# A change to a kernel

A Trainium2 kernel in raw Bass. Each change is traced through the code before it is run; then its result is given, and at the end why.

## The inputs

From the reference program:

~~~python
D_MODEL = 2048
BATCH = 1
SEQ = 256
DEPTH = 1
CHUNK = 64
N_MIXERS = 2
N_RWKV = (DEPTH + N_MIXERS - 1) // N_MIXERS
N_MAMBA = DEPTH // N_MIXERS
RWKV_HEAD = 64
RWKV_HEADS = D_MODEL // RWKV_HEAD
LORA_DECAY = 96
LORA_ICLR = 96
LORA_VALUE = 64
LORA_GATE = 256
GN_EPS = 64e-5
SSM_INNER = 2 * D_MODEL
SSM_HEAD = 64
SSM_HEADS = SSM_INNER // SSM_HEAD
SSM_GROUPS = 8
SSM_HPG = SSM_HEADS // SSM_GROUPS
SSM_STATE = 128
SSM_CONV = 4
SSM_BC = SSM_GROUPS * SSM_STATE
SSM_CONV_DIM = SSM_INNER + 2 * SSM_BC
SSM_PROJ = SSM_INNER + SSM_CONV_DIM + SSM_HEADS
FFN_HIDDEN = 5504
FFN_CONV = 3
RMS_EPS = 1e-6
N_MOD = 6
ATTN_WIDTH = D_MODEL // 2
HEAD_DIM = 64
N_Q_HEADS = ATTN_WIDTH // HEAD_DIM
N_KV_HEADS = 2
GROUP = N_Q_HEADS // N_KV_HEADS
KV_WIDTH = N_KV_HEADS * HEAD_DIM
WINDOW = 128
BLOCK = 128
RNN_WIDTH = D_MODEL - ATTN_WIDTH
RNN_HEAD_DIM = 128
N_RNN_HEADS = RNN_WIDTH // RNN_HEAD_DIM
MIX_WIDTH = ATTN_WIDTH + RNN_WIDTH
D_FF = 4 * D_MODEL
EPS = 1e-6
def setup_inputs(seed=0):
    out = dict(first_inputs(seed))
    for name, value in second_inputs(seed + 1).items():
        if name != "x":
            out[name + "_2"] = value
    return out
def setup_inputs(seed=0):
    import zlib
    import numpy as np
    out = dict(_drawn_inputs(seed))
    spreads = {}
    factors = {'rwkv_w1': 3.418,
     'rwkv_w2': 3.391,
     'rwkv_a0': 2.79,
     'rwkv_ln_b': 8.0,
     'ffn_conv_b': 8.0,
     'rnn_lb_logits_2': 8.0,
     'rnn_norm_gain_2': 2.827,
     'attn_sinks_2': 2.728,
     'attn_out_gain_2': 3.177}
    for name, (base, spread) in spreads.items():
        noise = np.random.default_rng([zlib.crc32(name.encode()), seed]).standard_normal(out[name].shape)
        drawn = base * np.exp(spread * noise) if base else spread * noise
        out[name] = jnp.asarray(drawn.astype(out[name].dtype))
    for name, factor in factors.items():
        out[name] = (out[name] * factor).astype(out[name].dtype)
    return out
~~~

## The kernel

This version passes the check below. Parts that the changes do not touch are left out, as marked.

~~~python
from contextlib import ExitStack
import numpy as np
import concourse.bass as bass
from concourse import mybir
ALU = mybir.AluOpType
ACT = mybir.ActivationFunctionType
AX = mybir.AxisListType.X
F32 = mybir.dt.float32
FR = mybir.dt.float32r
U32 = mybir.dt.uint32
P = 128
T = 256
# ... lines 13 to 15 left out
NF = FFN // P
PROJ = 5376
NP_ = PROJ // P
DFF = 8192
# ... lines 20 to 25 stand in the diff
ADA_BANK = (2, 3, 2) + (7,) * 9
ROW_BANKS = ((0, 1), (4, 7))
EARLY = 32
MASKED = 5
VEC_FIELDS = [
    ("c", 16), ("ada_b", 96), ("ada_table", 96), ("norm_mix_pre", 16), ("norm_mix_post", 16),
    ("norm_ffn_pre", 16), ("norm_ffn_post", 16), ("rwkv_mu", 96), ("rwkv_w0", 16), ("rwkv_a0", 16),
    ("rwkv_k_k", 16), ("rwkv_k_a", 16), ("rwkv_r_k", 16), ("rwkv_ln_w", 16), ("rwkv_ln_b", 16),
# ... lines 34 to 37 left out
CST_FIELDS = [("ident", 128), ("ones", 128), ("blk", 128), ("gmask", 128), ("lmask", 384), ("istack", 64),
# ... lines 39 to 51 left out
class Steps:
    def __init__(self, sem, names):
        self.sem, self.n = sem, len(names)
        self.place = {name: i + 1 for i, name in enumerate(names)}
    def __call__(self, b, name):
        return self.sem, b * self.n + self.place[name]
# ... lines 58 to 72 left out
def two_blocks(nc, A):
    ctx = ExitStack()
    with ctx:
        def sem(name):
            return ctx.enter_context(nc.semaphore("s_" + name))
# ... lines 78 to 129 left out
        for tiles in p_groups:
            runs = []
            for tile in tiles:
                if runs and tile == sum(runs[-1]):
                    runs[-1] = (runs[-1][0], runs[-1][1] + 1)
                else:
                    runs.append((tile, 1))
            segs.append(runs)
# ... lines 138 to 140 left out
        for q in range(4):
            segs = [[(i, 4)] for i in range(16 * q, 16 * q + 16, 4)]
            f1 = plan_gemm(A["w_up_2"][0], segs, list(range(ND)))
            g_m.append((f1, plan_gemm(A["w_down_2"][0], quads, list(range(16 * q, 16 * q + 16)))))
        stream = []
        for piece in range(4):
            stream += plan_ada(piece)
        stream[30:30] = flat(g_r)[1:2]
        stream[28:28] = flat(g_r)[0:1]
        rest = [x for piece in range(4, 12) for x in plan_ada(piece)]
# ... lines 151 to 160 stand in the diff
                for ci, c in enumerate(chunks):
                    stream += [c] + ([rest.pop(0)] if rest and ci > 1 else [])
        stream += flat(g_p)
        end_p = len(stream)
        stream += flat(g_o2)
        for f1, f2 in g_m:
            stream += flat(f1) + flat(f2)
        end_m = len(stream)
        place = {c["number"]: i for i, c in enumerate(stream) if c["kind"] == "w"}
# ... lines 170 to 186 left out
        s_ada, s_adamm, s_mod = sem("ada"), sem("adamm"), sem("mod")
        s_bar = sem("bar")
        s_sc, s_bt, s_ga, s_gb = sem("sc"), sem("bt"), sem("ga"), sem("gb")
        s_sq, s_sp, s_sqmm, s_rt, s_rst = sem("sq"), sem("sp"), sem("sqmm"), sem("rt"), sem("rst")
# ... lines 191 to 193 left out
        s_rs, s_xn, s_pm, s_pg, s_um = sem("rs"), sem("xn"), sem("pm"), sem("pg"), sem("um")
# ... lines 195 to 201 left out
        s_ps, s_at = sem("ps"), sem("at")
        s_out, s_pn = sem("out"), sem("pn")
        aP = Steps(sem("aP"), "z a n bt0 bt1 g0 g1 g2 g3 bb bv".split())
        aA = Steps(sem("aA"), "kk sq s1 a1 lg pp pm cu rs kp0 bkt0 bkt1 uv1".split())
# ... lines 206 to 212 stand in the diff
        tA = Steps(sem("tA"), [f"q{lv}" for lv in range(6)])
        sP = Steps(sem("sP"), "u0 t0 s0 y0 u1 t1 s1 y1 u2 t2 s2 y2 u3 t3 y3".split())
        sA = Steps(sem("sA"), "r0 r1 r2 r3 y1".split())
        sV = Steps(sem("sV"), "u0 stt0 sd0 st0 u1 stt1 sd1 st1 u2 stt2 sd2 u3".split())
        halves_of = [f"L{n}_{i}" for n in range(8) for i in range(2)]
        gP = Steps(sem("gP"), "d0 d1 L0_0 L0_1 it0 it1".split() + halves_of[2:]
                   + "o0 o1 n0 o2 n1 o3 n2 n3 b0 b1 b2 b3".split())
        gA = Steps(sem("gA"), "lb f q g cq1 ck1 it0 it1".split()
                   + [f"{x}{n}" for n in range(2, 7) for x in ("cq", "ck")] + "L5_0 L5_1 cq7 ck7".split()
                   + "L6_0 L6_1 L7_0 L7_1 sq0 sq1 sq2 sq3 rt".split())
        gV = Steps(sem("gV"), "lb0 lb2 lb3 lbr lb4 lb5 ff ky fq e1 d0 d1 q1 k1".split()
                   + [x for n in range(MASKED) for x in (f"L{n}_0", f"L{n}_1", f"e{n + 2}", f"q{n + 2}", f"k{n + 2}")]
                   + "q7 k7 og0 og1 og2 og3 rs rc fin0 fin1 fin2 fin3".split())
        hP = Steps(sem("hP"), "sc tr av".split())
        hA = Steps(sem("hA"), "ex pr pt".split())
# ... lines 228 to 233 stand in the diff
        for gm in [g_r, g_k, g_v, g_o] + [x for p in g_f for x in p] + [g_p, g_o2] + [x for p in g_m for x in p]:
            for g, chunks in enumerate(gm.groups):
                for ch in chunks:
# ... lines 237 to 242 left out
        V = sb(ctx, "V", [P, NVEC])
        C = sb(ctx, "C", [P, NCST])
        MOD = sb(ctx, "MOD", [P, 96])
        BT = sb(ctx, "BT", [P, 96])
# ... lines 247 to 249 left out
        OMKA = GB
        RST = sb(ctx, "RST", [P, T])
        MX = sb(ctx, "MX", [P, 4, T])
        XX = sb(ctx, "XX", [P, 4, T])
# ... lines 254 to 256 left out
        banks = [pair_wt[:, 0, :], pair_wt[:, 1, :], pair_q[:, 0, :], pair_q[:, 1, :]]
# ... lines 258 to 295 left out
        sets = [{n: sb(st_s, f"{n}{q}", shape) for n, shape in (
# ... lines 297 to 303 left out
        Y1s = [MX[:, 2 * q:2 * q + 2, :].rearrange("p i t -> p (i t)") for q in range(2)]
        Y2 = XX[:, 0:2, :].rearrange("p i t -> p (i t)")
# ... lines 306 to 349 left out
        def vec(name, j=0, n=None):
            at, size = VOFF[name]
            return V[:, at + j:at + j + (size - j if n is None else n)]
# ... lines 353 to 355 left out
        ident, ones, blk = cst("ident"), cst("ones"), cst("blk")
# ... lines 357 to 459 left out
        READER = {"z": (aA, "s1"), "a": (aA, "a1"), "n": (aV, "max"), "bt0": (aA, "bkt0"),
                  "bt1": (aA, "bkt1"), "g0": (aV, "gm0"), "g1": (aV, "gm1"), "g2": (aV, "gm2"), "g3": (aV, "gm3"),
                  "bb": (aV, "bo"), "bv": (aA, "uv1"), "v": (zA, "lg"),
                  "g": (zV, "out")}
        side_bank, side_before, read_by = {}, {}, []
# ... lines 465 to 474 stand in the diff
                    side_bank[key] = banks[6 + u % 2]
                    side_before[key] = read_by[u - 2] if u > 1 else None
                    steps, step = READER[name]
                    read_by.append(steps(b, step))
# ... lines 479 to 530 left out
        for (a, a_end), (f1, f2) in zip(thirds, g_f):
            for g, chunks in enumerate(f1.groups):
                i0 = a + 2 * g
                f_uses.append((i0, min(2, a_end - i0)))
        ring_of = [("a", 0, end_r, None), ("s", end_r, end_s, (s_bar, 4)), ("b", end_s, end_p, (s_bar, 8)),
                   ("d", end_p, end_m, (s_tile, g_p.tile_end))]
        def tag_of(i):
            return next(tag for tag, lo, hi, _ in ring_of if lo <= i < hi)
        def acc_of(tag, piece):
            return ACC[tag][:, 0 if tag == "b" else piece % 2, :]
        slot_of, landed, seen = [], [], [0] * RAWN
        for tag, lo, hi, _ in ring_of:
            for i in range(lo, hi):
                slot = (i - lo) % DEPTH[tag]
                slot_of.append(slot)
                seen[slot] += 16 * len(stream[i]["parts"])
                landed.append((s_raw[slot], seen[slot]))
        def sync_program(sp):
            for tag, lo, hi, free in ring_of:
                if free and tag != "b":
# ... lines 551 to 557 stand in the diff
                        sp.wait_ge(*aG(7, "zu"))
                    if tag == "b" and i == lo + 1:
                        sp.wait_ge(*tA(7, "q5"))
                    if tag == "b" and i == lo + 2:
                        sp.wait_ge(*free)
                    if i >= lo + DEPTH[tag]:
                        old = stream[i - DEPTH[tag]]
                        if old["kind"] == "ada":
                            sp.wait_ge(s_ada, ada_done(old["number"]))
                            if old["number"] < EARLY:
                                sp.wait_ge(s_adp, old["number"] + 1)
                        else:
                            sp.wait_ge(s_wl, old["number"] + 1)
                    for dst, src in stream[i]["parts"]:
                        sp.dma_start(dst(RAW[tag], slot_of[i]), src).then_inc(s_raw[slot_of[i]], 16)
            for q in range(4):
                sp.wait_ge(s_xn, 3 * ND + 4 * q + 4)
                sp.dma_start(A["out"][:, 4 * q:4 * q + 4, :], X[:, 4 * q:4 * q + 4, :]).then_inc(s_out, 16)
            sp.wait_ge(s_out, 64)
        def tensor_program(pe):
# ... lines 578 to 583 stand in the diff
            def early_half(i):
                item = stream[i]
                piece, kc = item["piece"], item["kc"]
                if kc == 0 and piece == 1:
                    take7()
# ... lines 589 to 591 left out
                for m in range(2):
                    mm = pe.matmul(banks[ROW_BANKS[piece % 2][m]][0:1, :], SC[:, 2 * kc + 1:2 * kc + 2],
                                   RAW["a"][:, slot_of[i], 1024 + m * 512:1536 + m * 512], start=(kc == 0), stop=False,
                                   skip_group_check=True)
                mm.then_inc(s_adp, 1)
            def early_rows(piece):
                pe.wait_ge(s_ada, ada_done(8 * piece + 7))
                for m in range(2):
                    mm = pe.matmul(banks[ROW_BANKS[piece % 2][m]][0:1, :], ones[:, 0:1],
                                   acc_of("a", piece)[:, m * 512:m * 512 + 512], start=False, stop=True,
                                   skip_group_check=True)
                mm.then_inc(s_row, 1)
            def early_column(piece):
                pe.wait_ge(s_rowc, piece + 1)
                if piece == 2:
                    pe.wait_ge(s_mod, 1)
# ... lines 608 to 610 left out
                mm.then_inc(s_adamm, 1)
                if piece == 3:
                    last7[0] = (s_mod, 4)
            def low_rank(j):
                for which, lw, outs in ((0, LW1, [(5, 0, 0, 96)]), (1, LA1, [(5, T, 0, 96)]),
# ... lines 616 to 618 left out
                    for b, z, o, m in outs:
                        mm = pe.matmul(banks[b][0:m, z:z + T], lw[:, j, o:o + m], R[:, n % 4, :],
                                       start=(j == 0 and z == 0), stop=(j == ND - 1), skip_group_check=True)
                    mm.then_inc(s_lora, 1)
            def walk_to(end):
                while at[0] < end:
                    item, tag = stream[at[0]], tag_of(at[0])
                    at[0] += 1
                    if item["kind"] == "ada" and item["number"] < EARLY:
                        early_half(at[0] - 1)
# ... lines 629 to 645 stand in the diff
                    pe.wait_ge(s_sq, sq_at[stage] + j + 1)
                pe.matmul(banks[7][:, 0:T], ones, XX[:, (xx_at[stage] + j) % 4, :], start=(j == 0),
                          stop=(j >= n - 2 if j < n_pair[stage] else j == n - 1),
                          skip_group_check=True).then_inc(s_sqmm, 1)
                if square_done(stage, j)[1] == sum_end[stage]:
                    last7[0] = (s_rt, rms_no[stage] + 1)
# ... lines 652 to 660 left out
            def gemm(gm, acts, ready, limit, stage=None, hook=None):
                for g, chunks in enumerate(gm.groups):
                    nt = n_tiles(gm, g)
                    for ci, ch in enumerate(chunks):
# ... lines 665 to 668 left out
                        def high(kk_, k, t, half):
# ... lines 670 to 673 left out
                            pe.matmul(banks[tile_bank[i]][:, z:z + T], WH[tag][:, w, o:o + P],
                                      acts(k)[:, z:z + T], start=(k == 0 and half == 0), stop=False,
                                      skip_group_check=True)
# ... lines 677 to 717 left out
            def side(r):
                b = r + 1 if r < 7 else None
                e = r - 2 if r > 1 else None
                if b is not None:
                    s, j0 = sets[b % 3], 2 * b
                    AR, BO = s["AR"], s["BO"]
# ... lines 724 to 735 left out
                if b is not None:
                    pe.wait_ge(*aA(b, "sq"))
                    pe.matmul(take("a", b, "n")[:, :], blk, kp[:, :], start=True, stop=True).then_inc(aP.sem, 1)
                yield
                if e is not None:
# ... lines 741 to 748 stand in the diff
                        mm = pe.matmul(bank[:, m:m + 1], ACC["s"][:, piece % 2, m * P:(m + 1) * P], ones[:, 0:1],
                                       start=True, stop=True)
                    mm.then_inc(s_adamm, 1)
# ... lines 752 to 780 left out
                if b is not None:
                    pe.wait_ge(*aV(b, "bo1"))
                    pe.matmul(take("a", b, "bb")[:, :], blk, BO[:, :], start=True, stop=True).then_inc(aP.sem, 1)
# ... lines 784 to 790 left out
            def stage_t(b):
                GM, QS = sets[b % 3]["GM"], QSS[b % 2]
# ... lines 793 to 795 left out
                for lv in range(6):
# ... lines 797 to 803 left out
                    if lv == 0:
                        for n, (m, u0) in enumerate(QUADRANTS):
                            eye = istack[64 - u0:128 - u0, :]
                            pe.matmul(pair_at(pair_q, m, 64 - u0), eye, eye, start=n in (0, 1, 8, 9), stop=False,
                                      skip_group_check=True)
# ... lines 809 to 827 left out
            def stage_s(b):
                s = sets[b % 3]
                AR, GM, BKT, UV, QS = s["AR"], s["GM"], s["BKT"], s["UV"], QSS[b % 2]
# ... lines 831 to 834 left out
                for c in range(4):
# ... lines 836 to 871 left out
                    for i in range(2):
                        for h in range(2):
                            k = slice(64 * h, 64 * h + 64)
                            mm = pe.matmul(yv[k, i, c, :], UV[:, 2 * i + cp, par, k],
                                           GM[:, 2 * (i * 4 + c) + h, 64:128], start=(i == 0), stop=(c == 0),
                                           skip_group_check=True)
                    if c:
                        for i in range(2):
                            mm = pe.matmul(yv[:, i, c, :], SD[:, i, :], AR[:, i * 4 + c, 64:128], start=False, stop=True,
                                           skip_group_check=True)
# ... lines 882 to 1088 left out
        def scalar_program(act):
# ... lines 1090 to 1108 left out
            def root(stage):
                act.wait_ge(s_sqmm, sum_end[stage])
                act.activation(rst(stage), banks[7][:, 0:T], ACT.Sqrt, scale=1.0 / (P * n_sq[stage]),
                               bias=cst("eps")).then_inc(s_rt, 1)
# ... lines 1113 to 1130 left out
            def residual(stage, gm, first):
# ... lines 1132 to 1134 left out
                for j in range(12, ND):
                    act.activation(R[:, j, :], R[:, j, :], ACT.Copy, scale=GB[:, j:j + 1]).then_inc(s_rs, 1)
            def raw_norm(stage, behind, dst, gain, first):
                for j in range(ND):
# ... lines 1139 to 1141 left out
                    act.activation(dst(j)[:, 0:T], X[:, j, :], ACT.Copy, scale=vec(gain, j, 1)).then_inc(s_xh, 1)
# ... lines 1143 to 1182 left out
            def prenorm(stage, dst, scale, bias, first):
                for j in range(ND):
# ... lines 1185 to 1188 left out
                    act.activation(MX[:, i, :], MX[:, i, :], ACT.Identity, scale=scale(j),
                                   bias=bias(j)).then_inc(s_pn, 1)
                    act.wait_ge(s_pn, j + 1)
                    act.activation(dst(j)[:, 0:T], MX[:, i, :], ACT.Copy).then_inc(s_xh, 1)
            def side(r):
                b = r + 1 if r < 7 else None
                e = r - 2 if r > 1 else None
                if b is not None:
                    s, j0 = sets[b % 3], 2 * b
                    BKT, UV = s["BKT"], s["UV"]
# ... lines 1199 to 1206 left out
                    for i in range(2):
                        a = act.activation(b2(sig)[:, i, :], a_bank(b, "z")[:, i * T:(i + 1) * T], ACT.Sigmoid,
                                           bias=vec("rwkv_w0", j0 + i, 1))
                    a.then_inc(aA.sem, 1)
                    act.wait_ge(*aP(b, "a"))
                    for i in range(2):
                        a = act.activation(b2(a_)[:, i, :], a_bank(b, "a")[:, i * T:(i + 1) * T], ACT.Sigmoid,
                                           bias=vec("rwkv_a0", j0 + i, 1))
                    a.then_inc(aA.sem, 1)
                yield
                if e is not None:
                    act.wait_ge(*sA(e, "y1"))
                    act.activation(Y2, Y1s[e % 2], ACT.Square).then_inc(zA.sem, 1)
                if b is not None:
                    act.wait_ge(*aV(b, "max"))
                    act.activation(kp[:, :], kp[:, :], ACT.Ln).then_inc(aA.sem, 1)
                    act.activation(pp[:, :], cum[:, :], ACT.Exp, scale=-KAPPA).then_inc(aA.sem, 1)
                    act.wait_ge(*aG(b, "pm"))
                    act.activation(pm[:, :], pm[:, :], ACT.Exp, scale=-KAPPA).then_inc(aA.sem, 1)
                    act.activation(cum[:, :], cum[:, :], ACT.Exp, scale=KAPPA).then_inc(aA.sem, 1)
                    act.wait_ge(*aA(b, "lg"))
                    act.activation(sig[:, :], kp[:, :], ACT.Exp, scale=-0.5).then_inc(aA.sem, 1)
                    act.wait_ge(*aA(b, "rs"))
                    for i in range(2):
                        a = act.activation(b2(kp)[:, i, :], b2(a_)[:, i, :], ACT.Identity,
                                           scale=vec("rwkv_k_a", j0 + i, 1), bias=OMKA[:, j0 + i:j0 + i + 1])
# ... lines 1233 to 1235 left out
                if e is not None:
                    act.wait_ge(*zP(e, "v"))
                    act.activation(Y2, e_bank(e, "v")[:, :], ACT.Ln, scale=1.0 / 64, bias=cst("eps_head")).then_inc(
                        zA.sem, 1)
                    act.wait_ge(*zA(e, "lg"))
# ... lines 1241 to 1254 stand in the diff
                        act.wait_ge(*sP(b - 3, "y3"))
                    for gg in range(2):
                        act.wait_ge(*aP(b, f"bt{gg}"))
                        act.activation(BKT[:, 4 * gg:4 * gg + 4, :], b4(a_bank(b, f"bt{gg}")),
# ... lines 1259 to 1276 left out
            def stage_s(b):
# ... lines 1278 to 1287 left out
                if b > 1:
                    act.wait_ge(*zV(b - 2, "out"))
                act.activation(Y1s[b % 2], Y_BANK[:, :], ACT.Copy).then_inc(sA.sem, 1)
                yield
            def heads():
                for n in range(66):
                    h = n // 4
                    sl = h % 2
                    if n % 4 == 0 and h < 16:
# ... lines 1297 to 1302 left out
                        act.activation(sm[:, 4:6], sm[:, 0:2], ACT.Exp,
                                       bias=vec("attn_sinks_2", h, 1)).then_inc(hA.sem, 1)
                    if n % 4 == 1:
                        if h < 16:
# ... lines 1307 to 1309 left out
                            act.activation(SS[:, sl, 128:384], SS[:, sl, 128:384], ACT.Copy,
                                           scale=sm[:, 7:8]).then_inc(hA.sem, 1)
# ... lines 1312 to 1320 left out
            def gained(j):
                act.wait_ge(s_nm, nm_at["at"] + j + 1)
                act.activation(R[:, j, :], MX[:, (mx_at["at"] + j) % 4, :], ACT.Copy,
                               scale=vec("attn_out_gain_2", j, 1)).then_inc(s_h, 1)
# ... lines 1325 to 1437 left out
            def h_tile(j):
                act.wait_ge(s_gb, 1 + j // 8)
                act.wait_ge(s_nm, nm_at["x"] + j + 1)
                act.activation(HV[:, j, 1:T + 1], MX[:, mx_no("x", j) % 4, :], ACT.Identity, scale=GA[:, j:j + 1],
                               bias=MOD[:, j:j + 1]).then_inc(s_h, 1)
# ... lines 1443 to 1499 left out
            for f1, f2 in g_f:
                for g, chunks in enumerate(f1.groups):
# ... lines 1502 to 1513 left out
                    for t in range(2 * nt):
# ... lines 1515 to 1517 left out
                        act.activation(CVR[:, u, :], UT[:, u, 2:T + 2], ACT.Identity,
                                       scale=V[:, cwo + 172 + tile:cwo + 172 + tile + 1],
                                       bias=V[:, cbo + tile:cbo + tile + 1]).then_inc(s_cv, 1)
# ... lines 1521 to 1571 left out
        def vector_program(dve):
            tally = Tally()
            at = [0]
            unread = []
            def ada_finish(now=None):
                while unread and (now is None or unread[0][1] + 3 <= now):
# ... lines 1578 to 1585 stand in the diff
                j = 2 * kc + k
                src = RAW[tag][:, slot_of[i], k * 1024:(k + 1) * 1024]
                dve.wait_ge(*landed[i])
                if j:
                    dve.wait_ge(s_ada, ada_half_no(stream[i]["number"], k) - 1)
                    dve.scalar_tensor_tensor(out=acc, in0=src, scalar=SC[:, j:j + 1], in1=acc, op0=ALU.mult,
                                             op1=ALU.add).then_inc(s_ada, 1)
                else:
                    if piece > 1:
                        dve.wait_ge(s_adamm, piece if tag == "b" else piece - 1)
                    dve.tensor_scalar(acc, src, SC[:, j:j + 1], None, ALU.mult).then_inc(s_ada, 1)
            def walk_to(end):
                while at[0] < end:
                    i = at[0]
                    item, slot, tag = stream[i], slot_of[i], tag_of(i)
# ... lines 1601 to 1642 left out
            def evac_to(dst):
                def evac(gm, g):
                    for t in range(n_tiles(gm, g)):
                        i, d = gm.base[g] + t, dst(gm, g, t)
                        dve.wait_ge(s_evh, tally.up("evh"))
                        dve.tensor_tensor(d, banks[tile_bank[i]][:, T:2 * T], d, ALU.add).then_inc(s_ev, 1)
                return evac
            def accumulate(gm, g, first, end):
                for t in range(first, end):
                    i, d = gm.base[g] + t, to_r(gm, g, t)
                    dve.wait_ge(s_tile, i + 1)
                    dve.tensor_tensor(d, banks[tile_bank[i]][:, 0:T], d, ALU.add).then_inc(s_acc, 1)
                    dve.wait_ge(s_acc, tally.up("acc"))
                    dve.tensor_tensor(d, banks[tile_bank[i]][:, T:2 * T], d, ALU.add).then_inc(s_ev, 1)
            def mixed(dst, j, which, xu):
                col = VOFF["rwkv_mu"][0] + 16 * which + j
                dve.scalar_tensor_tensor(out=dst, in0=XX[:, xu % 4, :], scalar=V[:, col:col + 1],
                                         in1=HV[:, j, 1:T + 1], op0=ALU.mult, op1=ALU.add).then_inc(s_mix, 1)
# ... lines 1661 to 1688 left out
            def first_gain(half):
                z = slice(8 * half, 8 * half + 8)
                dve.wait_ge(s_mod, 2 * half + 2)
                dve.tensor_scalar(GA[:, z], MOD[:, 16 + 8 * half:24 + 8 * half], 1.0, None, ALU.add).then_inc(s_ga, 1)
                dve.wait_ge(s_ga, half + 1)
                dve.tensor_tensor(GA[:, z], GA[:, z], vec("norm_mix_pre", 8 * half, 8), ALU.mult).then_inc(s_gb, 1)
# ... lines 1695 to 1705 left out
            def residual(stage, lo=None, first=None):
                rms(stage)
                for jj in range(8 + (2 if lo else 1)):
# ... lines 1709 to 1714 left out
                    if 0 < jj < 9:
                        dve.wait_ge(s_pm, pm_at[stage] + jj)
                        x = X[:, 2 * jj - 2:2 * jj, :]
                        dve.tensor_tensor(x, MX[:, (u - 2) % 4:(u - 2) % 4 + 2, :], x, ALU.add).then_inc(s_xn, 2)
# ... lines 1719 to 1750 left out
            def side(r):
# ... lines 1752 to 1754 left out
                if e is not None:
                    y, k0 = Y1s[e % 2], 2 * e
                if b is not None:
                    s, j0 = sets[b % 3], 2 * b
                    AR, GM, BO, DM, DC = s["AR"], s["GM"], s["BO"], s["DM"], s["DC"]
                    dve.wait_ge(*aA(b, "s1"))
                    for i in range(2):
                        d = dve.tensor_tensor_scan(b2(cum)[:, i, :], M64, b2(sig)[:, i, :], 0.0, ALU.mult, ALU.add)
# ... lines 1763 to 1774 left out
                    dve.tensor_tensor(AR[:, :, 64:128], R[:, j0:j0 + 2, :].rearrange("p i (c t) -> p (i c) t", c=4),
                                      b8(pp), ALU.mult).then_inc(aV.sem, 1)
                yield
# ... lines 1778 to 1785 stand in the diff
                yield
                if b is not None:
                    dve.wait_ge(*aA(b, "pm"))
# ... lines 1789 to 1794 left out
                        dve.wait_ge(*aP(b - 1, "g3"))
                    dve.tensor_tensor(bkv[:, :, 1:3, :], halves(sig), halves(cum), ALU.mult).then_inc(aV.sem, 1)
                    dve.wait_ge(*aG(b, "kp"))
# ... lines 1798 to 1808 stand in the diff
                    for i in range(2):
                        d = dve.scalar_tensor_tensor(out=b2(BO)[:, i, :], in0=R[:, j0 + i, :],
                                                     scalar=vec("rwkv_r_k", j0 + i, 1), in1=b2(kp)[:, i, :],
# ... lines 1812 to 1821 left out
                if e is not None:
                    dve.wait_ge(*zP(e, "g"))
                    dve.wait_ge(*zV(e, "add"))
                    dve.tensor_tensor(R[:, k0:k0 + 2, :], b2(e_bank(e, "g")), b2(y), ALU.mult).then_inc(zV.sem, 1)
# ... lines 1826 to 1830 left out
            def stage_t(b):
                wide = istack[:, None, None, :].to_broadcast([P, 2, 4, 64])
                for lv in range(6):
# ... lines 1834 to 1837 left out
                    if lv == 0:
                        dve.wait_ge(*tV(b, "w0"))
                        dve.tensor_tensor(two4(TS), two4(WS), wide, ALU.add).then_inc(tV.sem, 1)
                    yield
                    if 0 < lv < 5:
                        dve.wait_ge(*tP(b, f"t{lv}"))
                        dve.tensor_tensor(two4(TS), pair_all(pair_wt), two4(TS), ALU.add).then_inc(tV.sem, 1)
                yield
            def stage_s(b):
                s, j0 = sets[b % 3], 2 * b
                UV, BO = s["UV"], s["BO"]
                sv = U_BANK[:, 0:128].rearrange("p (i n) -> p i n", i=2)
                for c in range(4):
# ... lines 1851 to 1859 left out
                    if c < 3:
# ... lines 1861 to 1863 left out
                        if c:
                            dve.wait_ge(*sV(b, f"st{c - 1}"))
                            dve.tensor_tensor(STT[:, :, :], sv, ST[:, :, :], ALU.add).then_inc(sV.sem, 1)
# ... lines 1867 to 1871 left out
                                          STT[:, :, None, :].to_broadcast([P, 2, 2, 64]), dm,
                                          ALU.mult).then_inc(sV.sem, 1)
                        if c < 2:
# ... lines 1875 to 1886 stand in the diff
                    if h < 16:
                        sm, sl = SM[:, h, :], h % 2
                    if n % 4 == 0 and h < 16:
# ... lines 1890 to 1895 left out
                        dve.scalar_tensor_tensor(out=SS[:, sl, 0:128], in0=DIST[:, 128:256], scalar=slope,
                                                 in1=banks[6][:, 0:128], op0=ALU.mult, op1=ALU.add)
                        dve.scalar_tensor_tensor(out=SS[:, sl, 128:384], in0=DIST, scalar=slope,
                                                 in1=banks[6][:, 128:384], op0=ALU.mult,
                                                 op1=ALU.add).then_inc(hV.sem, 1)
# ... lines 1901 to 1906 left out
                    if n % 4 == 1 and h < 16:
                        dve.wait_ge(*hA(h, "ex"))
                        dve.tensor_tensor(sm[:, 6:8], sm[:, 2:4], sm[:, 4:6], ALU.add).then_inc(hV.sem, 1)
# ... lines 1910 to 1912 left out
            def lower_bounds():
# ... lines 1914 to 1920 left out
                dve.tensor_tensor(LB[:, :, 3], LB[:, :, 1], LB[:, :, 2], ALU.add).then_inc(gV.sem, 1)
# ... lines 1922 to 1926 left out
                dve.tensor_scalar(LB[:, :, 5], LB[:, :, 4], -1.0, 1.0, ALU.mult, ALU.add).then_inc(gV.sem, 1)
# ... lines 1928 to 1944 left out
            def beside_p():
                slots, bounds = heads(), lower_bounds()
                def hook(g, ci):
# ... lines 1948 to 1955 left out
                    if g == 10 and ci == 1:
                        dve.wait_ge(s_wl, g_p.end)
                        dve.wait_ge(*gV(0, "ff"))
                        dve.tensor_scalar(KY[:, :, :], FR_, -1.0, 1.0, ALU.mult, ALU.add).then_inc(gV.sem, 1)
# ... lines 1960 to 2011 left out
            def hgrn():
                def masked(n):
                    h = 2 ** n
                    mk = MK[:, 64 * n:64 * n + 64].rearrange("p (g b t) -> p g b t", g=1, t=h)
                    for i in range(2):
                        dve.wait_ge(*gP(0, f"L{n}_{i}"))
                        dve.wait_ge(*gV(0, f"L{n - 1}_{i}" if n else f"d{i}"))
                        dve.copy_predicated(am_part(i, h), mk.to_broadcast([P, 8, 64 // h, h]),
                                            l_part(f"L{n}_{i}", h)).then_inc(gV.sem, 1)
# ... lines 2021 to 2024 left out
                def gated(step):
                    o = R[:, 8 + 2 * step:10 + 2 * step, :]
                    dve.wait_ge(*gA(0, f"sq{step}"))
# ... lines 2028 to 2045 left out
                dve.tensor_scalar(HN[:, :], banks[7][:, 0:16], 1.0 / 128, 1e-6, ALU.mult, ALU.add).then_inc(gV.sem, 1)
# ... lines 2047 to 2057 left out
            dve.tensor_tensor(BT[:, :], vec("ada_b"), vec("ada_table"), ALU.add).then_inc(s_bt, 1)
# ... lines 2059 to 2072 left out
            ada_finish()
# ... lines 2074 to 2082 left out
            ada_finish()
            barrier(dve, tally)
            dve.wait_ge(s_m64, 16)
            weave(side(-1))
# ... lines 2087 to 2098 stand in the diff
                      ada_round(r) if r < 8 else first_weights() if r == 8 else None)
            barrier(dve, tally)
            lim = g_p.end
            split_all("o", xb)
# ... lines 2103 to 2108 stand in the diff
            dve.wait_ge(s_ga, 3)
            dve.tensor_tensor(GA[:, :], GA[:, :], vec("norm_ffn_pre"), ALU.mult).then_inc(s_gb, 1)
            prenorm("f", xb, g_f[0][0].first)
            n_ut, n_val, group = 0, 0, 0
            for f1, f2 in g_f:
                for g, chunks in enumerate(f1.groups):
# ... lines 2115 to 2118 left out
                    for t in range(2 * nt):
                        i, u = f1.base[g] + t, (n_ut + t) % 4
                        dve.wait_ge(s_evh, tally.up("evh"))
                        dve.tensor_tensor(UT[:, u, 2:T + 2], banks[tile_bank[i]][:, T:2 * T], UT[:, u, 2:T + 2],
                                          ALU.add).then_inc(s_ev, 1)
                    for t in range(2 * nt):
# ... lines 2125 to 2128 left out
                        dve.scalar_tensor_tensor(out=y, in0=UT[:, u, 1:T + 1],
                                                 scalar=V[:, cwo + 86 + tile:cwo + 86 + tile + 1], in1=y,
                                                 op0=ALU.mult, op1=ALU.add).then_inc(s_cv1, 1)
                        dve.wait_ge(s_cv1, n_ut + t + 1)
                        dve.scalar_tensor_tensor(out=y, in0=UT[:, u, 0:T], scalar=V[:, cwo + tile:cwo + tile + 1],
                                                 in1=y, op0=ALU.mult, op1=ALU.add).then_inc(s_cv2, 1)
# ... lines 2135 to 2146 left out
                if f2 is g_f[-1][1]:
                    ada_finish()
                    dve.wait_ge(s_mod, 12)
# ... lines 2150 to 2165 left out
            for f1, f2 in g_m:
                for g, chunks in enumerate(f1.groups):
                    for ch in chunks:
                        walk(min(ch["number"] + 2, lim - 1))
                    for t in range(4):
                        i, y = f1.base[g] + t, UM[:, (n_um + t) % 4, :]
                        dve.wait_ge(s_evh, tally.up("evh"))
                        dve.tensor_tensor(y, banks[tile_bank[i]][:, T:2 * T], y, ALU.add).then_inc(s_ev, 1)
# ... lines 2174 to 2194 left out
        def gpsimd_program(pool):
# ... lines 2196 to 2203 left out
            def pair_sums(stage):
                for j in range(0, n_pair[stage], 2):
                    u = xx_at[stage] + j
                    pool.wait_ge(s_sq, sq_at[stage] + j + 2)
                    pool.tensor_tensor(XX[:, u % 4, :], XX[:, u % 4, :], XX[:, (u + 1) % 4, :],
                                       ALU.add).then_inc(s_sp, 1)
# ... lines 2210 to 2342 left out
~~~

## The check

Each version is built for the chip and then run in the instruction-level simulator with its race detector on. The run must end, and the outputs must be finite and agree with the reference within bounds. A version can fail by a data race, a semaphore race, a deadlock, NaN or inf, wrong values, a read of memory that it has not written, or a refusal by the build. The simulator fills memory that was never written with NaN and refuses most reads of bytes that still belong to an earlier tile. The race detector takes semaphore waits and drains, with what follows from them, as order. Queue order serves between TensorE's matmuls and transposes, except in the row-tile case below; on another engine it does not order a compute instruction's write after an earlier compute instruction's read, whatever the distance. It also counts as data races, when nothing orders them, two engines on one PSUM bank and 32-partition quadrant, reads included; two matmuls from different row tiles of one tiling mode into one bank and quadrant; and two Pool instructions in which different Q7 cores both read or both write the same 16 partitions, the cores being counted from each operand's start partition. A wait on an engine's compute instruction covers its earlier compute instructions. Most reads of SBUF or PSUM bytes last written under another tensor's name are refused, padding included.

## Change 1, to the kernel above

~~~diff
--- before.py
+++ after.py
@@ -20,6 +20,7 @@
 NU = DFF // P
 KAPPA = float(np.exp(-0.5))
 RAWN = 4
+PIECE_AT = {3: 6, 6: 7, 8: 8}
 DEPTH = {"a": 4, "s": 2, "b": 4, "d": 4}
 WN = 3
 ADA_BLOCK = (0, 2, 1, 3) + tuple(range(4, 12))
@@ -151,10 +152,10 @@
         for n, c in enumerate(flat(g_r) + flat(g_k) + flat(g_v)):
             stream += [c] * (n > 1) + ([rest.pop(0)] if n % 16 in (3, 5, 7, 9, 11) or n == 45 else [])
         end_r = len(stream)
-        stream += [rest.pop(0) for _ in range(32)]
+        stream += [rest.pop(0) for _ in range(24)]
         end_s = len(stream)
         for n, c in enumerate(flat(g_o)):
-            stream += [c]
+            stream += [c] + ([rest.pop(0)] if 2 <= n < 10 else [])
         for f1, f2 in g_f:
             stream += flat(f1)
             for chunks in f2.groups:
@@ -206,7 +207,7 @@
         aV = Steps(sem("aV"), "cum max ar1 kkn ar0 bk1 bk bo1 gm0 gm1 gm2 gm3 bo".split())
         aG = Steps(sem("aG"), "pm kp ka zu0 zu".split())
         zP = Steps(sem("zP"), "v g".split())
-        zA = Steps(sem("zA"), "sq lg rs ln".split())
+        zA = Steps(sem("zA"), "sq lg rs".split())
         zV = Steps(sem("zV"), "nrm add out".split())
         tP = Steps(sem("tP"), [f"{x}{lv}" for lv in range(6) for x in "wtq" if x != "t" or 0 < lv < 5])
         tV = Steps(sem("tV"), [f"{x}{lv}" for lv in range(6) for x in "wt" if x != "t" or lv < 5])
@@ -228,6 +229,8 @@
         hV = Steps(sem("hV"), "ss mx nm dn rc".split())
         def ada_half_no(number, k):
             return number + 1 if number < EARLY else EARLY + 2 * (number - EARLY) + k + 1
+        def ada_cols(piece):
+            return T + 8 * piece if 8 < piece < 10 else 0
         def ada_done(number):
             return ada_half_no(number, 1)
         chunk_done, n_used = {}, 0
@@ -465,10 +468,10 @@
         for r in range(-1, 10):
             for kind, name in ROUND:
                 b = r + 1 if kind == "a" else r - 2
-                if kind == "p" and r in (2, 4, 6, 8):
+                if kind == "p" and r in PIECE_AT:
                     side_bank[kind, r, name] = banks[6 + len(read_by) % 2]
                     side_before[kind, r, name] = read_by[len(read_by) - 2]
-                    read_by.append((s_mod, 6 + r // 2))
+                    read_by.append((s_mod, PIECE_AT[r] + 1))
                 elif kind != "p" and 0 <= b < 8:
                     u = len(read_by)
                     key = (kind, b, name)
@@ -551,7 +554,7 @@
                     sp.wait_ge(*free)
                 for i in range(lo, hi):
                     if tag == "b" and i == lo:
-                        sp.wait_ge(s_ada, ada_done(8 * 9 + 7))
+                        sp.wait_ge(s_ada, ada_done(8 * 8 + 7))
                         sp.wait_ge(*aP(7, "bv"))
                         sp.wait_ge(*aA(7, "uv1"))
                         sp.wait_ge(*aV(7, "bo"))
@@ -578,6 +581,7 @@
             tally = Tally()
             at = [0]
             last7 = [None]
+            column7 = []
             def take7():
                 if last7[0] is not None:
                     pe.wait_ge(*last7[0])
@@ -629,17 +633,24 @@
                     elif item["kind"] == "ada" and item["kc"] == 7:
                         piece = item["piece"]
                         pe.wait_ge(s_ada, ada_done(item["number"]))
-                        take7()
+                        z = ada_cols(piece)
+                        if not z:
+                            take7()
                         for m in range(8):
-                            mm = pe.matmul(banks[7][:, m:m + 1], acc_of(tag, piece)[:, m * P:(m + 1) * P],
-                                           ones[:, 0:1], start=True, stop=True)
+                            mm = pe.matmul(banks[7][:, z + m:z + m + 1], acc_of(tag, piece)[:, m * P:(m + 1) * P],
+                                           ones[:, 0:1], start=not z, stop=True, skip_group_check=True)
                         mm.then_inc(s_adamm, 1)
-                        last7[0] = (s_mod, piece + 1)
+                        if z:
+                            column7.append((s_mod, piece + 1))
+                        else:
+                            last7[0] = (s_mod, piece + 1)
             def walk(number):
                 walk_to(place[number] + 1)
             def stat(stage, j, n):
                 if j == 0:
                     take7()
+                if column7:
+                    pe.wait_ge(*column7.pop())
                 if j < n_pair[stage]:
                     pe.wait_ge(s_sp, pair_at_[stage] + j // 2 + 1)
                 else:
@@ -741,8 +752,8 @@
                     pe.wait_ge(*zA(e, "sq"))
                     pe.matmul(take("e", e, "v")[:, :], blk, Y2, start=True, stop=True).then_inc(zP.sem, 1)
                 yield
-                if r in (2, 4, 6, 8):
-                    piece = 5 + r // 2
+                if r in PIECE_AT:
+                    piece = PIECE_AT[r]
                     bank = take("p", r, "w")
                     pe.wait_ge(s_ada, ada_done(8 * piece + 7))
                     for m in range(8):
@@ -1241,14 +1252,6 @@
                     act.activation(Y2, Y2, ACT.Exp, scale=-0.5).then_inc(zA.sem, 1)
                 yield
                 yield
-                if e is not None:
-                    y, k0 = Y1s[e % 2], 2 * e
-                    act.wait_ge(*zV(e, "nrm"))
-                    for i in range(2):
-                        yi = y[:, i * T:(i + 1) * T]
-                        a = act.activation(yi, yi, ACT.Identity, scale=vec("rwkv_ln_w", k0 + i, 1),
-                                           bias=vec("rwkv_ln_b", k0 + i, 1))
-                    a.then_inc(zA.sem, 1)
                 yield
                 if b is not None:
                     if b > 2:
@@ -1578,8 +1581,8 @@
                     piece = unread.pop(0)[0]
                     dve.wait_ge(s_adamm, piece + 1)
                     o = 8 * ADA_BLOCK[piece]
-                    dve.tensor_tensor(MOD[:, o:o + 8], banks[ADA_BANK[piece]][:, 0:8], BT[:, o:o + 8],
-                                      ALU.add).then_inc(s_mod, 1)
+                    dve.tensor_tensor(MOD[:, o:o + 8], banks[ADA_BANK[piece]][:, ada_cols(piece):ada_cols(piece) + 8],
+                                      BT[:, o:o + 8], ALU.add).then_inc(s_mod, 1)
             def ada_half(i, k):
                 tag, piece, kc = tag_of(i), stream[i]["piece"], stream[i]["kc"]
                 acc = acc_of(tag, piece)
@@ -1778,8 +1781,8 @@
                 if b is not None:
                     dve.wait_ge(*aA(b, "rs"))
                     dve.tensor_tensor(kk[:, :], kk[:, :], sig[:, :], ALU.mult).then_inc(aV.sem, 1)
-                if r in (2, 4, 6, 8):
-                    piece = 5 + r // 2
+                if r in PIECE_AT:
+                    piece = PIECE_AT[r]
                     dve.wait_ge(s_adamm, piece + 1)
                     dve.tensor_tensor(MOD[:, 8 * piece:8 * piece + 8], side_bank["p", r, "w"][:, 0:8],
                                       BT[:, 8 * piece:8 * piece + 8], ALU.add).then_inc(s_mod, 1)
@@ -1798,11 +1801,19 @@
                     dve.tensor_tensor(bkv[:, :, 0:4:3, :], halves(kp), halves(cum), ALU.mult).then_inc(aV.sem, 1)
                 if e is not None:
                     dve.wait_ge(*zA(e, "rs"))
-                    dve.tensor_tensor(y, y, Y2, ALU.mult).then_inc(zV.sem, 1)
+                    for i in range(2):
+                        z = slice(i * T, i * T + T)
+                        d = dve.scalar_tensor_tensor(out=y[:, z], in0=y[:, z], scalar=vec("rwkv_ln_w", k0 + i, 1),
+                                                     in1=Y2[:, z], op0=ALU.mult, op1=ALU.mult)
+                    d.then_inc(zV.sem, 1)
                 yield
                 if e is not None:
-                    dve.wait_ge(*zA(e, "ln"))
-                    dve.tensor_tensor(y, y, sets[e % 3]["BO"][:, :], ALU.add).then_inc(zV.sem, 1)
+                    dve.wait_ge(*zV(e, "nrm"))
+                    for i in range(2):
+                        z = slice(i * T, i * T + T)
+                        d = dve.scalar_tensor_tensor(out=y[:, z], in0=y[:, z], scalar=vec("rwkv_ln_b", k0 + i, 1),
+                                                     in1=sets[e % 3]["BO"][:, z], op0=ALU.add, op1=ALU.add)
+                    d.then_inc(zV.sem, 1)
                 if b is not None:
                     if e is not None:
                         dve.wait_ge(*zV(e, "add"))
@@ -1875,12 +1886,11 @@
                             dve.tensor_tensor(ST[:, :, :], STT[:, :, :], dec, ALU.mult).then_inc(sV.sem, 1)
             def ada_round(r):
                 yield
-                for m in range(4):
+                for m in range(3):
                     for k in range(2):
-                        ada_half(end_r + 4 * r + m, k)
+                        ada_half(end_r + 3 * r + m, k)
                         yield
-                        if m + k < 4:
-                            yield
+                        yield
             def heads():
                 for n in range(66):
                     h = n // 4
@@ -2087,12 +2097,12 @@
             def first_weights():
                 for _ in range(8):
                     yield
+                for _ in range(3):
+                    yield
                 at[0] = end_s
-                dve.wait_ge(s_ada, ada_done(8 * 9 + 7))
-                dve.wait_ge(s_adamm, 10)
+                dve.wait_ge(s_ada, ada_done(8 * 8 + 7))
+                dve.wait_ge(s_adamm, 9)
                 walk(g_o.first)
-                for _ in range(3):
-                    yield
                 walk(g_o.first + 1)
             for r in range(10):
                 weave(stage_t(r) if r < 8 else None, stage_s(r - 1) if 0 < r < 9 else None, side(r),
@@ -2103,6 +2113,7 @@
             dve.wait_ge(s_mod, 6)
             gates(vec("norm_mix_post"), MOD[:, 32:48])
             gemm(g_o, lim, evac_to(to_r))
+            ada_finish()
             residual("o")
             dve.wait_ge(s_mod, 10)
             dve.tensor_scalar(GA[:, :], MOD[:, 64:80], 1.0, None, ALU.add).then_inc(s_ga, 1)
~~~

### Trace

1. Hunks in order.
- `PIECE_AT = {3: 6, 6: 7, 8: 8}`: round to piece map.
- Stream: ring "s" takes 24 ada items, not 32; 8 items are woven after `g_o` chunks n = 2..9 in ring "b".
- `zA` loses step `ln`.
- `ada_cols`: T + 8·piece for piece 9 only, which is 328.
- Side bank table: "p" entries at r = 3, 6, 8; readers `(s_mod, 7)`, `(s_mod, 8)`, `(s_mod, 9)`.
- SP, first "b" load: waits `ada_done(71)`.
- PE: `column7` list; piece 9 goes to `banks[7][:, 328:336]` with `start=False` and no `take7()`; `stat` pops a wait.
- PE `side`: pieces by `PIECE_AT`.
- ACT `side`: affine block removed, with its wait on `zV(e, "nrm")`.
- DVE `ada_finish`: reads bank columns at `ada_cols(piece)`.
- DVE `side`: pieces by `PIECE_AT`; `nrm` and `add` become two `scalar_tensor_tensor` each.
- DVE `ada_round`: 3 items a round, different yields.
- DVE `first_weights`: yields moved, waits `ada_done(71)` and `s_adamm` 9.
- `ada_finish()` added after `gemm(g_o, ...)`.

2. Item counts. The old ring "s" held 32 items, pieces 6..9, finished at r = 2, 4, 6, 8 as 5 + r//2 = 6, 7, 8, 9. Ring "a" thus ends with piece 5. The new ring holds numbers 48..71. `ada_round(r)` covers 48+3r..50+3r: number 55 (end of piece 6) in r = 2, 63 in r = 5, 71 in r = 7. PE consumes pieces at r = 3, 6, 8, each after its last item, so `pe.wait_ge(s_ada, ada_done(8 * piece + 7))` is met by an earlier DVE round. Items 72..79 go after `g_o` chunks 2..9; pieces 10 and 11 stay in the FFN section.

3. Reuse of `ACC["s"]`. In `ada_half` with j = 0: `dve.wait_ge(s_adamm, piece if tag == "b" else piece - 1)`. Piece 8 starts at number 64, r = 5, m = 1, slot 0, and needs `s_adamm` ≥ 7, which PE gives for piece 6 at r = 3. Piece 7 starts at number 56, r = 2, and needs 6, given in ring "a". No cycle, and PE's read of slot 0 is done before the overwrite. Piece 9 uses `ACC["b"][:, 0]` and waits `s_adamm` ≥ 9, given at r = 8.

4. Counts of `s_mod` and `s_adamm`. Side rounds raise `s_mod` to 7, 8, 9, matching `read_by`. Piece 9 raises `s_adamm` to 10, and `ada_finish` waits `piece + 1` = 10, then raises `s_mod` to 10. `dve.wait_ge(s_mod, 10)` follows `residual("o")`, and the added `ada_finish()` empties `unread` before it. The line that fills `unread` (1601 to 1642) is left out.

5. Side bank parity. Moving the "p" entries shifts the alternation, but every entry still takes `banks[6 + u % 2]` and, after the first two, waits `read_by[u - 2]`, computed from one table for all engines. The moved yields in `ada_round` shift DVE order within a round; `ROUND` and `weave` are left out, so a wait cycle there cannot be traced.

6. GroupNorm arithmetic. Old: (y·Y2)·w + b, then + BO. New: (y·w)·Y2, then (y + b) + BO. The same values up to rounding. All operands are SBUF, the scalar is a `[P, 1]` slice of V, all starting at partition 0. The second pair waits `zV(e, "nrm")`, which sits on the last instruction of the first pair and covers the earlier one. The halves `z` are disjoint.

7. Waits lost with the ACT block. ACT waited `zV(e, "nrm")`, DVE's read of Y2. Does ACT's next write of Y2, `act.activation(Y2, Y1s[e % 2], ACT.Square)` for e+1, still come after that read? It waits only `sA(e+1, "y1")`, ACT's own copy. That copy waits `zV(b - 2, "out")` with b = e+1, that is out(e−1), one block too early. A transitive chain in round r (e = r−2, b = r+1): ACT waits `aP(b, "bt0")` later in the same round; that matmul produces the transposes into BKT's bank after DVE's `bk` steps. On DVE, `bk` (line 1798) comes just before `nrm`, so it does not cover it. ACT step `uv1` waits on `bv`, which follows `bb` in `aP`; `bb` waits `aV(b, "bo1")`, and `bo1` is issued after `dve.wait_ge(*zV(e, "add"))`. For r ≤ 6 this orders nrm(e) before ACT's end of round r, provided the left-out lines 1259 to 1276 wait on `aP(b, "bv")`, as `READER` maps `"bv"` to `(aA, "uv1")`.

8. Rounds with b = None: r = 7, 8, 9, e = 5, 6, 7. The Square of e = 6 in round 8 must follow nrm(5) of round 7; the Square of e = 7 in round 9 must follow nrm(6) of round 8. The `side` chain of step 7 is absent. Remaining ACT waits in round 7 include `zP(5, "v")`, before nrm; `stage_s(6)` with `zV(4, "out")`; `tP(7, ...)` and `sP(6, ...)` waits. `sA(6, "y1")` follows PE's `y3`, which follows `sV(6, "u3")`-class DVE steps late in round 7, and a wait on a DVE instruction covers earlier ones. If `u3` is issued after `nrm` in the weave, the order holds. `nrm` sits after roughly three or four yields of `side`; `u3` belongs to the last of four chunks of `stage_s`. The yields of `stage_s` are left out; the position of chunk 3 at the end of the round favours the order. The same holds for e = 7 through `stage_s(7)` in round 8.

9. Bank 7 during `g_o`. Piece 9 writes columns 328..335 with `start=False`. The Trainium skill, "PSUM — Partial Sum Buffer", states that a first matmul clears the written-bits of the whole bank on its quadrants, and that a matmul without the flag overwrites where the bit is clear. `stat` writes `banks[7][:, 0:T]` with `start=(j == 0)`. Item 79 follows chunk 9; if `stat("o", 0)` precedes it, columns 328.. have clear bits, the write overwrites, and the running sum in 0..255 keeps its bits. If no `stat` has run yet, the bits stem from the last side matmul over 512 columns and the write adds onto stale data, also without `take7()`. `g_o` has 16 output tiles in groups; the hook that calls `stat` (652 to 717) is left out, so the position is not shown.

10. Bank conflict between DVE's read and PE's sums. The same page counts two engines on one bank and quadrant as a collision. After piece 9, the next `stat` waits `(s_mod, 10)` before its matmul. DVE's read waits `s_adamm` ≥ 10, which covers all earlier matmuls. ACT's `root` reads bank 7 after `s_sqmm` reaches `sum_end`, which follows a `stat` that waited on `s_mod` 10. Closed by `pe.wait_ge(*column7.pop())`.

11. Deadlock on that wait? `ada_finish(now)` fires once `unread[0][1] + 3 <= now`, within DVE's walk, or at the new call after `gemm`. PE stalls at the next `stat`; DVE must reach its read without PE progress beyond that point. DVE splits weights ahead of PE, bounded by `WN = 3`. Whether three steps fit before PE's stall depends on left-out lines; the printed lines show no cycle.

12. SP. The first "b" load waits `ada_done(71)`, the last read of ring "s". Slot reuse for ada items waits `ada_done(old["number"])`.

13. Weighing. No printed line shows a certain fault. The open points are the Y2 write after read for e = 6, 7 (step 8), the bit state at column 328 (step 9) and the stall of step 11. The riskiest new access is DVE's read of `banks[7][:, 328:336]` amid the running sum, closed by `pe.wait_ge(*column7.pop())` and `dve.wait_ge(s_adamm, piece + 1)`. The forecast is a pass, with a data race on Y2 as the next most likely result.

Verdict before the run: it passes the check (chance of passing: 57 in 100).

### Result

The version passed the check. It also gave the right result on a Trainium2 chip.

## Why change 1 passed

A near version failed with a data race:

~~~text
PsumBankConflict: PSUM bank conflict (core 0): PE WRITE(ps7) and the earlier DVE READ(ps7) both use PSUM bank 7, partitions 0-31, and nothing orders them: the earlier instruction is DVE instruction #798 and engine PE is only synchronized with DVE instructions through #797.
Prior Instruction I-6946 : DVE TensorTensor wait:S[s_adamm]>=10 out=[dt.float32@MOD_set+72:[[96, 128], [1, 8]]] in=[dt.float32@ps7_set+328:[[512, 128], [1, 8]], dt.float32@BT_set+72:[[96, 128], [1, 8]]] op=AluOpType.add  update:S[s_mod]++1
[cut]
~~~

From that version to this one:

~~~diff
--- before.py
+++ after.py
@@ -582,4 +582,5 @@
             at = [0]
             last7 = [None]
+            column7 = []
             def take7():
                 if last7[0] is not None:
@@ -640,5 +641,7 @@
                                            ones[:, 0:1], start=not z, stop=True, skip_group_check=True)
                         mm.then_inc(s_adamm, 1)
-                        if not z:
+                        if z:
+                            column7.append((s_mod, piece + 1))
+                        else:
                             last7[0] = (s_mod, piece + 1)
             def walk(number):
@@ -647,4 +650,6 @@
                 if j == 0:
                     take7()
+                if column7:
+                    pe.wait_ge(*column7.pop())
                 if j < n_pair[stage]:
                     pe.wait_ge(s_sp, pair_at_[stage] + j // 2 + 1)
~~~

The exposed place is PSUM bank 7 during `g_o`. The change puts piece 9 at `ada_cols(9)` = 256 + 8·9 = 328 with `start=not z`, beside the sum that `stat` accumulates in `banks[7][:, 0:T]`. DVE's `ada_finish` reads columns 328 to 335 after `dve.wait_ge(s_adamm, piece + 1)`, which orders it after earlier matmuls but not before later ones.

The Trainium skill, "PSUM — Partial Sum Buffer", gives the rule: two engines on one bank and quadrant collide even at disjoint columns. The message applies the same rule.

The near version stored no wait for this piece: `if not z:` skipped `last7`, and `take7()` runs in `stat` only at `j == 0`. Its message names the read, I-6946, from `ps7_set+328` into `MOD_set+72`, waiting on `s_adamm` ≥ 10, and says PE is synchronized only through DVE instruction #797, one short of #798. The printed part of the message is cut before it names the PE instruction; the one wait that the diff adds stands in `stat`, ahead of its matmul into bank 7.

This version records `column7.append((s_mod, piece + 1))`, and the next `stat` runs `pe.wait_ge(*column7.pop())`. `s_mod` reaches 10 only when that read completes. Pieces with `z` = 0 keep `last7` and `take7()`. The chip run gave the right result; no chip run of the near version is shown.

The trace in hindsight. Step 10 decided it: it named the bank 7 conflict and closed it with `pe.wait_ge(*column7.pop())`; 328 and `s_adamm` 10 match the message.

The pass settles the open doubts for the check: no race on Y2 for e = 6, 7 (step 8), right values at column 328 since the simulator follows the written-bits (step 9), no stall (steps 5 and 11). The second fault named, the Y2 race, was not reported in this version.

Steps 4, 5, 7, 9 and 11 rested on left-out lines; step 8 guessed the weave order, and step 10 assumed a `stat` still follows piece 9.

To carry over. When a small matmul result is moved into free columns of a PSUM bank that holds an open accumulation, check that the next matmul of that accumulation waits on the semaphore of the other engine's read, not only the first matmul of the group. Disjoint columns in one bank and quadrant give no protection.
